# Re-timing the sum-of-squares work of the last x chunks against the weight splits in the first projection

A Trainium2 kernel in Tile, reviewed for correctness before it was run.

## The reference

~~~python
import jax, jax.numpy as jnp
from jax import lax
import numpy as np
D_MODEL = 2048
BATCH = 1
SEQ = 512
DEPTH = 1
N_HEADS = 8
N_KV_HEADS = 2
HEAD_DIM = 128
ATTN_WIDTH = N_HEADS * HEAD_DIM
KV_WIDTH = N_KV_HEADS * HEAD_DIM
Q_BLOCK = 128
ROPE_THETA = 10000.0
ROPE_PAIRS = HEAD_DIM // 4
GRID_W = 64
LRU_WIDTH = D_MODEL // 2
LRU_BLOCKS = 8
LRU_BW = LRU_WIDTH // LRU_BLOCKS
LRU_C = 8.0
CONV_W = 4
CONV_PAD = (2, 1)
MIX_WIDTH = ATTN_WIDTH + LRU_WIDTH
IN_WIDTH = ATTN_WIDTH + 2 * KV_WIDTH + ATTN_WIDTH + 2 * LRU_WIDTH
SPLITS = (ATTN_WIDTH,
          ATTN_WIDTH + KV_WIDTH,
          ATTN_WIDTH + 2 * KV_WIDTH,
          2 * ATTN_WIDTH + 2 * KV_WIDTH,
          2 * ATTN_WIDTH + 2 * KV_WIDTH + LRU_WIDTH)
EPS = 1e-6
kernel_name = "hymba_griffin_axialrope_hybrid_block"
def rms_norm(x, w):
    xf = x.astype(jnp.float32)
    y = xf * lax.rsqrt(jnp.mean(xf * xf, axis=-1, keepdims=True) + EPS)
    return (y * w.astype(jnp.float32)).astype(x.dtype)
def axial_rope_tables(seq_len):
    rows = seq_len // GRID_W
    row = jnp.repeat(jnp.arange(rows, dtype=jnp.float32), GRID_W)
    col = jnp.tile(jnp.arange(GRID_W, dtype=jnp.float32), rows)
    inv_freq = ROPE_THETA ** (-jnp.arange(ROPE_PAIRS, dtype=jnp.float32) / ROPE_PAIRS)
    ang_r = row[:, None] * inv_freq[None, :]
    ang_c = col[:, None] * inv_freq[None, :]
    return jnp.cos(ang_r), jnp.sin(ang_r), jnp.cos(ang_c), jnp.sin(ang_c)
def rope_half(x, cos, sin):
    c = cos[None, :, None, :]
    s = sin[None, :, None, :]
    x1, x2 = jnp.split(x, 2, axis=-1)
    return jnp.concatenate([x1 * c - x2 * s, x2 * c + x1 * s], axis=-1)
def apply_axial_rope(x, tables):
    cr, sr, cc, sc = tables
    xf = x.astype(jnp.float32)
    x_row, x_col = jnp.split(xf, 2, axis=-1)
    out = jnp.concatenate([rope_half(x_row, cr, sr), rope_half(x_col, cc, sc)], axis=-1)
    return out.astype(x.dtype)
def attention_group(q, k, v, q_norm_w, k_norm_w):
    B, S, _ = q.shape
    G = N_HEADS // N_KV_HEADS
    tables = axial_rope_tables(S)
    q = rms_norm(q.reshape(B, S, N_HEADS, HEAD_DIM), q_norm_w)
    k = rms_norm(k.reshape(B, S, N_KV_HEADS, HEAD_DIM), k_norm_w)
    q = apply_axial_rope(q, tables)
    k = apply_axial_rope(k, tables)
    v = v.reshape(B, S, N_KV_HEADS, HEAD_DIM)
    scale = HEAD_DIM ** -0.5
    nb = S // Q_BLOCK
    q_blocks = q.reshape(B, nb, Q_BLOCK, N_KV_HEADS, G, HEAD_DIM).transpose(1, 0, 3, 4, 2, 5)
    k_t = k.transpose(0, 2, 1, 3)
    v_t = v.transpose(0, 2, 1, 3)
    def block(qb):
        s = jnp.einsum('bkgqd,bksd->bkgqs', qb.astype(jnp.float32), k_t.astype(jnp.float32)) * scale
        p = jax.nn.softmax(s, axis=-1)
        return jnp.einsum('bkgqs,bksd->bkgqd', p, v_t.astype(jnp.float32)).astype(q.dtype)
    out = lax.map(block, q_blocks)
    return out.transpose(1, 0, 4, 2, 3, 5).reshape(B, S, ATTN_WIDTH)
def block_diag(x, w):
    B, S, _ = x.shape
    xb = x.reshape(B, S, LRU_BLOCKS, LRU_BW)
    return jnp.einsum('bsnc,ncd->bsnd', xb, w).reshape(B, S, LRU_WIDTH)
def linear_scan(a, b, reverse):
    def op(c1, c2):
        a1, b1 = c1
        a2, b2 = c2
        return a1 * a2, a2 * b1 + b2
    _, h = lax.associative_scan(op, (a, b), axis=1, reverse=reverse)
    return h
def rg_lru_direction(xf, wa, ba, wx, bx, lam, reverse):
    r = jax.nn.sigmoid(block_diag(xf, wa) + ba)
    i = jax.nn.sigmoid(block_diag(xf, wx) + bx)
    log_a = -LRU_C * r * jax.nn.softplus(-lam)
    a = jnp.exp(log_a)
    mult = jnp.sqrt(-jnp.expm1(2.0 * log_a))
    return linear_scan(a, mult * (i * xf), reverse)
def lru_group(xr, conv_w, conv_b, lru_wa, lru_ba, lru_wx, lru_bx, lru_lambda):
    xc = lax.conv_general_dilated(xr, conv_w.astype(xr.dtype), window_strides=(1,),
                                  padding=[CONV_PAD],
                                  dimension_numbers=('NWC', 'WIO', 'NWC'),
                                  feature_group_count=LRU_WIDTH) + conv_b
    xf = xc.astype(jnp.float32)
    h_fwd = rg_lru_direction(xf, lru_wa[0].astype(jnp.float32), lru_ba[0].astype(jnp.float32),
                             lru_wx[0].astype(jnp.float32), lru_bx[0].astype(jnp.float32),
                             lru_lambda[0].astype(jnp.float32), reverse=False)
    h_bwd = rg_lru_direction(xf, lru_wa[1].astype(jnp.float32), lru_ba[1].astype(jnp.float32),
                             lru_wx[1].astype(jnp.float32), lru_bx[1].astype(jnp.float32),
                             lru_lambda[1].astype(jnp.float32), reverse=True)
    return (h_fwd + h_bwd).astype(xr.dtype)
def setup_inputs(seed: int = 0) -> dict:
    key = jax.random.key(seed)
    ks = jax.random.split(key, 16)
    f32 = jnp.float32
    x = jax.random.normal(ks[0], (BATCH, SEQ, D_MODEL), f32)
    norm_w = 1.0 + 0.02 * jax.random.normal(ks[1], (D_MODEL,), f32)
    w_in = jax.random.normal(ks[2], (D_MODEL, IN_WIDTH), f32) * D_MODEL ** -0.5
    q_norm_w = 1.0 + 0.02 * jax.random.normal(ks[3], (HEAD_DIM,), f32)
    k_norm_w = 1.0 + 0.02 * jax.random.normal(ks[4], (HEAD_DIM,), f32)
    conv_w = jax.random.normal(ks[5], (CONV_W, 1, LRU_WIDTH), f32) * CONV_W ** -0.5
    conv_b = 0.01 * jax.random.normal(ks[6], (LRU_WIDTH,), f32)
    lru_wa = jax.random.normal(ks[7], (2, LRU_BLOCKS, LRU_BW, LRU_BW), f32) * LRU_BW ** -0.5
    lru_ba = 0.01 * jax.random.normal(ks[8], (2, LRU_WIDTH), f32)
    lru_wx = jax.random.normal(ks[9], (2, LRU_BLOCKS, LRU_BW, LRU_BW), f32) * LRU_BW ** -0.5
    lru_bx = 0.01 * jax.random.normal(ks[10], (2, LRU_WIDTH), f32)
    u = jax.random.uniform(ks[11], (2, LRU_WIDTH), f32, minval=0.9, maxval=0.999)
    a0 = u ** (1.0 / LRU_C)
    lru_lambda = jnp.log(a0) - jnp.log1p(-a0)
    attn_norm_w = 1.0 + 0.02 * jax.random.normal(ks[12], (ATTN_WIDTH,), f32)
    lru_norm_w = 1.0 + 0.02 * jax.random.normal(ks[13], (LRU_WIDTH,), f32)
    w_out = jax.random.normal(ks[14], (MIX_WIDTH, D_MODEL), f32) * MIX_WIDTH ** -0.5
    return {"x": x, "norm_w": norm_w, "w_in": w_in, "q_norm_w": q_norm_w, "k_norm_w": k_norm_w,
            "conv_w": conv_w, "conv_b": conv_b, "lru_wa": lru_wa, "lru_ba": lru_ba,
            "lru_wx": lru_wx, "lru_bx": lru_bx, "lru_lambda": lru_lambda,
            "attn_norm_w": attn_norm_w, "lru_norm_w": lru_norm_w, "w_out": w_out}
def hybrid_layer(x, norm_w, w_in, q_norm_w, k_norm_w, conv_w, conv_b, lru_wa, lru_ba, lru_wx,
                 lru_bx, lru_lambda, attn_norm_w, lru_norm_w, w_out):
    h = rms_norm(x, norm_w)
    proj = jnp.einsum('bsd,de->bse', h, w_in)
    q, k, v, g_attn, xr, g_lru = jnp.split(proj, SPLITS, axis=-1)
    attn_out = attention_group(q, k, v, q_norm_w, k_norm_w)
    lru_out = lru_group(xr, conv_w, conv_b, lru_wa, lru_ba, lru_wx, lru_bx, lru_lambda)
    mixed = jnp.concatenate([rms_norm(attn_out, attn_norm_w) * jax.nn.silu(g_attn),
                             rms_norm(lru_out, lru_norm_w) * jax.nn.silu(g_lru)], axis=-1)
    return x + jnp.einsum('bse,ed->bsd', mixed, w_out)
def reference(x, norm_w, w_in, q_norm_w, k_norm_w, conv_w, conv_b, lru_wa, lru_ba, lru_wx,
              lru_bx, lru_lambda, attn_norm_w, lru_norm_w, w_out):
    for _ in range(DEPTH):
        x = hybrid_layer(x, norm_w, w_in, q_norm_w, k_norm_w, conv_w, conv_b, lru_wa, lru_ba,
                         lru_wx, lru_bx, lru_lambda, attn_norm_w, lru_norm_w, w_out)
    return x
_drawn_inputs = setup_inputs
def setup_inputs(seed=0):
    import zlib
    import numpy as np
    out = dict(_drawn_inputs(seed))
    spreads = {}
    factors = {'norm_w': 3.044,
     'q_norm_w': 7.885,
     'k_norm_w': 7.817,
     'lru_ba': 54.462,
     'lru_bx': 42.226,
     'attn_norm_w': 31.492,
     'lru_norm_w': 29.702,
     'conv_b': 3.218}
    for name, (base, spread) in spreads.items():
        noise = np.random.default_rng([zlib.crc32(name.encode()), seed]).standard_normal(out[name].shape)
        drawn = base * np.exp(spread * noise) if base else spread * noise
        out[name] = __import__('jax').numpy.asarray(drawn.astype(out[name].dtype))
    for name, factor in factors.items():
        out[name] = (out[name] * factor).astype(out[name].dtype)
    return out
~~~

## The kernel before

This version passed the check below.

Parts that the change does not touch are left out, as marked.

~~~python
import itertools
from contextlib import ExitStack
import numpy as np
import concourse.bass as bass
import concourse.tile as tile
from concourse import mybir
from concourse._compat import with_exitstack
from concourse.masks import make_identity
F32 = mybir.dt.float32
F32R = mybir.dt.float32r
AF = mybir.ActivationFunctionType
ALU = mybir.AluOpType
AX = mybir.AxisListType
P = 128
SEQ = 512
DM = 2048
KT = DM // P
NT = SEQ // P
HD = 128
NH = 8
NKV = 2
G = NH // NKV
NB = 8
EPS = 1e-6
GRID_W = 64
ROPE_PAIRS = HD // 4
ROPE_THETA = 10000.0
LRU_K2, LRU_B4 = 12, 9
AHEAD = 600
SOON = 150
WARM, WARM2 = 11, 3
BEGIN, STEPS, LATE = 11, 2, 3
H = 256
B = 32
TURNED = 4
NQ = P // B
C_Q, C_K, C_GA, C_XR, C_GL = 0, 1024, 1536, 2560, 3584
R_CW, R_CB, R_BA, R_BX, R_LAM, R_AN, R_LN, R_END = 0, 32, 40, 56, 72, 88, 96, 104
# ... lines 39 to 59 left out
):
# ... lines 61 to 64 left out
    def opened(name, side):
        pools[name] = tc.alloc_tile_pool(name=name, bufs=1, side=side, reuse_waits="tile")
# ... lines 67 to 77 left out
    opened("pad", "right").tile([P, 8], F32, name="pad")
# ... lines 79 to 81 left out
    ps = ctx.enter_context(tc.tile_pool(name="ps", bufs=4, space=bass.MemoryType.PSUM))
    dram = ctx.enter_context(tc.tile_pool(name="dram", bufs=1, space=bass.MemoryType.DRAM))
# ... lines 84 to 87 left out
    def x2():
        return pools["xw"].tile([P, SEQ], F32R, tag="x2", bufs=32, name=nm("x2"))
    def k2(dt=F32, shape=(P, SEQ)):
        return pools["lru"].tile(list(shape), dt, tag="k2", bufs=LRU_K2, name=nm("k2"))
    def b4(dt=F32, shape=(P, 2, SEQ)):
        return pools["lru"].tile(list(shape), dt, tag="b4", bufs=LRU_B4, name=nm("b4"))
    def at(tag, bufs, shape, dt=F32):
        return pools["att"].tile([P, *shape], dt, tag=tag, bufs=bufs, name=nm(tag))
    def ev(dt=F32):
        for pool, n in (("lru", 4), ("qkv", 4), ("fin", 4)):
            if pool in pools:
                return pools[pool].tile([P, SEQ], dt, tag="ev", bufs=n, name=nm("ev"))
    def pj():
        return ps.tile([P, SEQ], F32, tag="pj", name=nm("pj"))
    def mm():
        return ps.tile([P, SEQ], F32, tag="mm", name=nm("mm"))
    def const(shape, name, dt=F32):
        return cp.tile(list(shape), dt, tag=name, name=name)
# ... lines 106 to 142 left out
    loads_done = {}
    def wraw(w, r0, c0, nk=1, queue=nc.sync):
        raw = wring.tile([P, 2, SEQ], F32, name=nm("wr"))
        src = w[r0 : r0 + 2 * P, c0 : c0 + SEQ].rearrange("(k p) e -> p k e", p=P)
        for k in range(nk):
            ks = slice(k * 2 // nk, (k + 1) * 2 // nk)
            loads_done[queue] = queue.dma_start(raw[:, ks, :], src[:, ks, :]).ins
            yield raw
    turn_of, split_done = [0], {}
    def wsplit(raw, k, copy=nc.scalar.copy):
        turn_of[0] += k
        pool = pools["wx" if "wx" in pools and turn_of[0] % 2 else "xw"]
        hi = pool.tile([P, SEQ], F32R, tag="wh", bufs=4, name=nm("wh"))
        lo = pool.tile([P, SEQ], F32R, tag="wl", bufs=4, name=nm("wl"))
        done = (
            copy(hi, raw[:, k, :]).ins,
            nc.vector.tensor_sub(lo, raw[:, k, :], f(hi)).ins,
        )
        split_done[-1] = split_done[turn_of[0] - k] = done
        return hi, lo
    def wload(w, r0, c0):
        with tc.high_priority(AHEAD):
            (raw,) = wraw(w, r0, c0)
            return [wsplit(raw, k) for k in range(2)]
    xh, xl = [None] * KT, [None] * KT
    ssq = const([P, NT, KT // 2], "ssq")
    highs, lows, x_parts = {}, {}, []
    def xload(c, nk=1):
        xc = b4(shape=(P, NT, 2 * P))
        for k in range(nk):
            ks = slice(k * 2 * P // nk, (k + 1) * 2 * P // nk)
            cs = slice(c * 2 * P + ks.start, c * 2 * P + ks.stop)
            nc.sync.dma_start(xc[:, :, ks], xf[:, cs].rearrange("(t p) d -> p t d", p=P))
            yield xc
    def behind(those):
        stack = ExitStack()
        for ins in those:
            stack.enter_context(tc.issue_after(ins))
        return stack
    def xturn(xc, kk, then=None, n=1):
        xh[kk], xl[kk] = x2(), x2()
        ks = slice(kk % 2 * P, (kk % 2 + 1) * P)
        parts_ = []
        for h in range(n):
            pt, w = mm(), SEQ // n
            for t in range(NT // n):
                nc.tensor.transpose(pt[:, t * P : (t + 1) * P], xc[:, h * NT // n + t, ks], ident)
            cols = slice(h * w, (h + 1) * w)
            with behind(split_done[-1] if kk > 3 else ()):
                highs[kk // 2] = nc.scalar.activation(
                    xh[kk][:, cols], pt[:, :w], AF.Identity, scale=nw[:, kk : kk + 1]
                ).ins
            parts_.append((pt[:, :w], cols))
        if then:
            then()
        for pt, cols in parts_:
            lows[kk // 2] = nc.vector.scalar_tensor_tensor(
                xl[kk][:, cols], pt, nw[:, kk : kk + 1], f(xh[kk][:, cols]),
                op0=ALU.mult, op1=ALU.subtract,
            ).ins
    def xsquare(xc, c):
        for t in range(NT):
            if c >= TURNED:
                nc.scalar.activation(
                    xc[:, t, :], xc[:, t, :], AF.Square, accum_out=ssq[:, t, c : c + 1]
                )
                continue
            nc.vector.scalar_tensor_tensor(
                xc[:, t, :], xc[:, t, :], 1.0, xc[:, t, :], op0=ALU.mult, op1=ALU.mult,
                accum_out=ssq[:, t, c : c + 1],
            )
    def blocks(u, t, src):
        return nc.vector.transpose(
            u[:, :, :, t, :].rearrange("p b k r -> p k b r"),
            src.rearrange("p (k b c) -> p k b c", k=2, c=B),
        ).ins
    def put_aside(u, tag, bufs):
        aside_ = dram.tile([P, NQ, 2 * SEQ // NQ], F32, name=nm(tag), tag=tag, bufs=bufs)
        nc.sync.dma_start(aside_, u.rearrange("p b k t r -> p b (k t r)"))
        return aside_
    def bring_back(to, aside_):
        src = aside_.rearrange("(i c) b x -> b c i x", c=B)
        for b in range(NQ):
            nc.sync.dma_start(
                to[b * B : (b + 1) * B].rearrange("p i k t r -> p i (k t r)"), src[b]
            )
    def carry(to, u):
        def at_(v, b):
            return v[b * B : (b + 1) * B]
        for d in range(1, NQ):
            for b in range(NQ):
                i = (b + d) % NQ
                nc.gpsimd.dma_start(at_(to, b)[:, i], at_(u, i)[:, b])
        with behind(split_done[2]):
            for b in range(NQ):
                nc.scalar.copy(at_(to, b)[:, b], at_(u, b)[:, b])
    def in_order(v):
        return v.rearrange("p (t i r) -> p i t r", t=NT, i=NQ)
    raw_x, blocked = {}, {}
    def lows_of(c):
        w3_low = split_done.get(3, ())[-1:]
        return {4: (), 5: (lows.get(2),), 6: (*w3_low, blocked.get(5)), 7: w3_low}[c]
    def xchunk(c):
        with tc.high_priority(AHEAD):
            (xc,) = xload(c)
        yield
        if c < TURNED:
            with tc.high_priority(AHEAD):
                for k in range(2):
                    xturn(xc, 2 * c + k)
            if c == 2:
                yield
            with behind(split_done[2][1:] if c == 2 else ()):
                xsquare(xc, c)
            yield
            return
        u, back = (
            ring.tile([P, NQ, 2, NT, B], F32, name=nm("xu")) for ring in (aring, hring)
        )
        raw_x[c] = xc
        with tc.high_priority(AHEAD), behind(lows_of(c)):
            for t in range(NT):
                blocked[c] = blocks(u, t, xc[:, t, :])
        yield
        with tc.high_priority(AHEAD):
            if c == TURNED:
                carry(back, u)
            else:
                there = put_aside(u, "xd", KT // 2 - TURNED - 1)
                yield
                bring_back(back, there)
        if c == TURNED:
            with tc.issue_after(highs[c - 1]):
                xsquare(xc, c)
        yield
        with tc.high_priority(AHEAD), behind(
            (*split_done[-1], blocked[TURNED + 1]) if c == TURNED else split_done[-1]
        ):
            for k in range(2):
                kk = 2 * c + k
                xh[kk], xl[kk] = x2(), x2()
                hi, lo = (in_order(v) for v in (xh[kk], xl[kk]))
                v = back[:, :, k]
                nc.gpsimd.tensor_scalar_mul(v, v, nw[:, kk : kk + 1])
                x_parts[:] = nc.scalar.copy(hi, v).ins, nc.vector.tensor_sub(lo, v, f(hi)).ins
        for n in {5: (5, 6), 6: (7,)}.get(c, ()):
            with behind(x_parts[:1]):
                xsquare(raw_x[n], n)
        yield
    last_pool = [None]
    def rsqrt_mean(dst, src, n, width):
        nc.gpsimd.tensor_scalar(dst, src, 1.0 / n, EPS, op0=ALU.mult, op1=ALU.add)
        last_pool[0] = nc.gpsimd.tensor_tensor(dst, dst, nhalf[:, :width], op=ALU.pow).ins
    rstd = const([P, NT], "rstd")
    rbc = const([P, SEQ], "rbc")
    def rows(dst, col, dg):
        shape = [P, NT, P]
        part = [const([P, NT], nm("part")) for _ in range(2)]
        parts = [dg() for _ in part]
        nc.vector.tensor_copy(part[0].bitcast(F32R), col)
        nc.vector.tensor_sub(part[1], col, part[0])
        for c, d in zip(part, parts):
            nc.vector.tensor_mul(
                d, ident[:, None, :].broadcast_to(shape), c[:, :, None].broadcast_to(shape)
            )
        yield
        pb = mm()
        for k, d in enumerate(parts):
            d = d.rearrange("p t q -> p (t q)")
            nc.tensor.matmul(pb, ones_r, d, start=k == 0, stop=k == 1)
        nc.vector.tensor_copy(dst, pb)
        yield
    def xstats():
        s = const([P, NT], "xsum")
        nc.vector.reduce_sum(s, ssq, axis=AX.X)
        rsqrt_mean(rstd, s, DM, NT)
        yield from rows(rbc, rstd, lambda: k2(F32R, (P, NT, P)))
    def proj_feat(c0, acc, first=None, given={}, take=None):
        acc += [pj() for _ in range(4)]
        for c in range(KT // 2):
            if c < 2 and first:
                for k, (wh, wl) in enumerate(given.get(c, first)):
                    for j, (w, x_) in enumerate(((wh, xh), (wl, xh), (wh, xl))):
                        for e in range(4):
                            nc.tensor.matmul(
                                acc[e], w[:, e * P : (e + 1) * P], x_[2 * c + k],
                                start=c == k == j == 0, stop=False,
                            )
                            if (j, e) in ((1, 1), (2, 3)):
                                yield c, 2 * k + j - 1
                        if c == k == j == 0:
                            yield None
                continue
            if take:
                ws = take()
            else:
                ws = given[c] if c in given else wload(w_in, c * 2 * P, c0)
            for e in range(4):
                es = slice(e * P, (e + 1) * P)
                for k, (wh, wl) in enumerate(ws):
                    kk = 2 * c + k
                    mm3(acc[e], wh[:, es], wl[:, es], xh[kk], xl[kk], kk == 0, kk == KT - 1)
                yield c, e
    def tok_block(acc, w, r0, c0, lh, ll, nk):
        acc += [pj() for _ in range(NT)]
        for c in range(nk // 2):
            ws = wload(w, r0 + c * 2 * P, c0)
            for t in range(NT):
                ts_ = slice(t * P, (t + 1) * P)
                for k, (wh, wl) in enumerate(ws):
                    kk = 2 * c + k
                    mm3(acc[t], lh[kk][:, ts_], ll[kk][:, ts_], wh, wl, kk == 0, kk == nk - 1)
                yield c, t
    def proj_tok(c0, acc):
        yield from tok_block(acc, w_in, 0, c0, xh, xl, KT)
    def weave(fill, chain):
        for n in chain:
            for _ in range(n):
                next(fill, None)
    def drain(fill):
        for _ in fill:
            pass
    c1 = const([P, 2 * NB], "c1")
    c2 = const([P, 2 * NB], "c2")
    def lru_consts():
        lam = vec[:, R_LAM : R_LAM + 2 * NB]
        w = 2 * NB
        a, y, s, s2, acc = (const([P, w], f"lc{j}") for j in range(5))
        nc.vector.tensor_scalar(a, lam, -1.0, None, op0=ALU.mult)
        nc.vector.tensor_tensor(a, a, lam, op=ALU.max)
        nc.scalar.activation(y, a, AF.Exp, scale=-1.0)
        nc.vector.tensor_scalar(s, y, 2.0, None, op0=ALU.add)
        nc.vector.reciprocal(s, s)
        nc.vector.tensor_mul(s, s, y)
        nc.vector.tensor_mul(s2, s, s)
        nc.vector.tensor_scalar(acc, s2, 1.0 / 17, 1.0 / 15, op0=ALU.mult, op1=ALU.add)
        for j in (13, 11, 9, 7, 5, 3, 1):
            nc.vector.tensor_mul(acc, acc, s2)
            nc.vector.tensor_scalar(acc, acc, 1.0 / j, None, op0=ALU.add)
        nc.vector.tensor_mul(acc, acc, s)
        nc.vector.tensor_scalar(a, lam, -1.0, 0.0, op0=ALU.mult, op1=ALU.max)
        nc.vector.scalar_tensor_tensor(a, acc, 2.0, a, op0=ALU.mult, op1=ALU.add)
        nc.vector.tensor_scalar(c1, a, -8.0, None, op0=ALU.mult)
        nc.vector.tensor_scalar(c2, a, -4.0, None, op0=ALU.mult)
    hp, ap_ = [None] * (NB // 2), [None] * (NH // 2)
    sums = {}
    def evac_bc(acc, first=()):
        res = []
        with tc.high_priority():
            for n, a in enumerate(acc):
                e = ev()
                with behind(first if n else ()):
                    nc.vector.tensor_mul(e, a, rbc)
                res.append(e)
        return res
    def lru_half(half, acc):
        grs = []
        for n in range(4 * half, 4 * half + 4):
            gr = k2(shape=(P, 4, P))
            with tc.high_priority(AHEAD):
                for k, w in ((0, lru_wa), (2, lru_wx)):
                    with tc.issue_after(loads_done["lru"]):
                        loads_done["lru"] = nc.sync.dma_start(
                            gr[:, k : k + 2, :], w[:, n].rearrange("d c e -> c d e")
                        ).ins
            grs.append(gr)
        xrs = evac_bc(acc)
        for b in range(0, 4, 2):
            bs = slice(b, b + 2)
            steps = ((6, 4, 8, 4), (10, 5, 8, 5))[half][bs]
            yield from lru_pair(4 * half + b, xrs[bs], grs[bs], steps, 99 if half and b else 0)
    def lru_pair(n0, xrs, grs, steps, rest):
        xcs, cs, rs, is_, ths = [], [], [], [], []
        for n, xr, gr in zip((n0, n0 + 1), xrs, grs):
            with tc.high_priority(AHEAD // 2):
                gh, gl = k2(F32R, (P, 4, P)), k2(F32R, (P, 4, P))
                nc.scalar.copy(gh, gr)
                nc.vector.tensor_sub(gl, gr, f(gh))
                xc = k2()
                xcs.append(xc)
                nc.scalar.activation(
                    xc, xr, AF.Identity, bias=v1(R_CB + n), scale=v1(R_CW + 2 * NB + n)
                )
                for j, o in ((0, -2), (1, -1), (3, 1)):
                    d0, d1 = max(0, -o), SEQ - max(0, o)
                    nc.vector.scalar_tensor_tensor(
                        xc[:, d0:d1], xr[:, d0 + o : d1 + o], v1(R_CW + j * NB + n),
                        xc[:, d0:d1], op0=ALU.mult, op1=ALU.add,
                    )
                ch, cl = k2(F32R), k2(F32R)
                nc.scalar.copy(ch, xc)
                nc.vector.tensor_sub(cl, xc, f(ch))
# ... lines 435 to 464 left out
        for b, n in enumerate((n0, n0 + 1)):
# ... lines 466 to 473 left out
            if b == 0:
                hp[n // 2] = hring.tile([P, 2, SEQ], F32, name=nm("hs"))
            nc.vector.tensor_add(hp[n // 2][:, b, :], i[:, 0, :], i[:, 1, :])
    def lru_squares():
        hsum = pools["rot"].tile([P, 2, SEQ], F32, tag="hsum", name="hsum")
        nc.scalar.activation(hsum, hp[0], AF.Square)
        for pair in hp[1:]:
            yield 2
            sq = pools["rot"].tile([P, 2, SEQ], F32, tag="hsq", bufs=1, name=nm("hsq"))
# ... lines 483 to 486 left out
    def rope_consts():
        rq, rk = (pools["rope"].tile([P, NT, 2, HD], F32, name=n, tag=n) for n in ("rq", "rk"))
# ... lines 489 to 510 left out
    def norm_rope(es, nh, tab):
        es = [e[:, : nh * HD].rearrange("p (h d) -> p h d", d=HD) for e in es]
        rs = []
        for e in es:
            r = pools["rot"].tile([P, nh], F32, tag=f"rr{nh}", bufs=NT, name=nm("rr"))
            for h in range(nh):
                sq = pools["rot"].tile([P, HD], F32, tag="sh", bufs=1, name=nm("sh"))
# ... lines 518 to 520 left out
        for t, (e, r) in enumerate(zip(es, rs)):
            sq = pools["rot"].tile([P, nh, HD], F32, tag="sq", bufs=2, name=nm("sq"))
# ... lines 523 to 537 left out
    def sent(es, nh, *us):
        us = us or [
            pools["rot"].tile([P, NQ, 2, NT, B], F32, tag="uq", bufs=2, name=nm("uq"))
# ... lines 541 to 547 left out
    def landed(aside_):
        to = pools["qkv"].tile([P, NQ, 2, NT, B], F32, tag="lq", bufs=2, name=nm("lq"))
# ... lines 550 to 555 left out
    def kv(es):
# ... lines 557 to 559 left out
        for t in range(NT):
            vv = es[t][:, NKV * HD :]
            vt = pools["qkv"].tile([P, 2, NKV * HD], F32R, tag="v", bufs=NT, name=nm("v"))
# ... lines 563 to 570 left out
        for h in range(NKV):
            yield (12, 4)[h]
            kt = pools["qkv"].tile([P, 2, SEQ], F32R, tag="kt", bufs=NKV, name=nm("kt"))
            kth[h], ktl[h] = kt[:, 0, :], kt[:, 1, :]
            those = split_head(pair, h, kth[h], ktl[h])
        parts = halved(
            sums["l"],
            lambda: pools["rope"].tile([P, SEQ], F32R, tag="kv", bufs=NT, name=nm("kv")),
# ... lines 579 to 606 left out
    def moved(turned_, half, his):
        aside_ = dram.tile([P, NQ, NT * H // NQ], F32, name=nm("pd"), tag="pd", bufs=2 * NH)
# ... lines 609 to 621 left out
    def values(h, hi, lo):
# ... lines 623 to 630 left out
        if h % 2 == 0:
            ap_[h // 2] = aring.tile([P, 2, SEQ], F32, name=nm("av"))
# ... lines 633 to 694 left out
    def fin_s(shape=(P, SEQ), dt=F32):
        return pools["fin"].tile(list(shape), dt, tag="s", bufs=2, name=nm("s"))
    eps = const([P, 48], "eps")
    nc.gpsimd.memset(eps, EPS)
    def halved(src, tile_of, those=()):
        hi, lo = tile_of(), tile_of()
        with behind(those):
            nc.scalar.copy(hi, src)
            nc.vector.tensor_sub(lo, src, f(hi))
        return hi, lo
    def spread(dst, parts, n, those=()):
# ... lines 706 to 709 left out
        for t in range(NT):
            ts_ = slice(t * P, (t + 1) * P)
            with behind(those):
                nc.vector.reciprocal(dst[:, ts_], dst[:, ts_])
    gbc = const([P, SEQ], "gbc")
# ... lines 715 to 717 left out
    NP = DM // (2 * P)
    tokens = [slice(t * P, (t + 1) * P) for t in range(NT)]
    def seven(pair, hi, lo):
        src = pair.rearrange("p k (j e) -> p (k j) e", e=H)
        res = pools["fin"].tile([P, 4, H], F32, tag="t4", bufs=2, name=nm("t4"))
# ... lines 723 to 729 left out
    def kept(pool, i):
        return [
            pools[pool].tile([P, 7, H], F32R, tag=f"{t}{i}", bufs=1, name=nm(t))
# ... lines 733 to 735 left out
    def split(*blocks):
        i = split_of[0] % 4
        split_of[0] += 1
        hi, lo = (
            pools["out" if i else "fin"].tile([P, 2, SEQ], F32R, tag=f"{t}{i}", bufs=1, name=nm(t))
# ... lines 741 to 749 left out
    t1, t2, t4, t30, t31 = (
        dram.tile([NP, P, SEQ + 16], F32, name=t, tag=t)[:, :, :SEQ]
# ... lines 752 to 787 left out
    def in_wr(n=2):
        return wring.tile([P, n, SEQ], F32, name=nm("wr"))
    def in_av(n=2):
        return aring.tile([P, n, SEQ], F32, name=nm("wr"))
    def in_kept(tag):
        return lambda: pools["out"].tile([P, 2, SEQ], F32, tag=tag, bufs=1, name=nm("wr"))
    def in_fin(tag, bufs, n):
        return pools["fin"].tile([P, n, SEQ], F32, tag=tag, bufs=bufs, name=nm("wr"))
# ... lines 796 to 843 left out
    def outputs(work):
# ... lines 845 to 861 left out
                    )
        def banks(*kinds):
            return [[kind() for _ in range(2)] for kind in kinds]
        with tc.high_priority(SOON):
            for u in (0, 1, 0, 0, 1):
                feed(u)
        next(work)
        feed(1)
        next(work)
        feed(2)
        for g in range(2):
            xs = [
                pools["out"].tile([P, NT, SEQ], F32, tag=t, bufs=1, name=nm(t))
                for t in ("xt", "cb")
            ]
            def leave(t, j, queue, e0=0, e1=SEQ):
                c0 = (2 * g + j) * SEQ
                queue.dma_start(of[tokens[t], c0 + e0 : c0 + e1], xs[j][:, t, e0:e1])
            def last(t0, j, acc, ss=range(2), e0=0, e1=SEQ):
                for s in ss:
                    to = xs[j][:, t0 + s, e0:e1]
                    nc.vector.tensor_add(to, to, acc[s][:, e0:e1])
                    queue = nc.scalar if e1 < SEQ else nc.sync
                    leave(t0 + s, j, queue if g else nc.gpsimd, e0, e1)
            p1, q5, q6, q7 = banks(*((mm, mm, pj, pj), (pj, mm, mm, pj))[g])
            for i in range(NP):
                u = 16 * g + i
                xb, yb = parts[u]
                product(p1, i, P1, xb, 1)
                if i < NP - 1:
                    product(q5, i, Q5, xb, 0)
                    next(work, None)
                    feed(u + 2)
                    product(q6, i, Q6, yb, 0)
                    product(q7, i, Q7, yb, 1)
                    feed(u + 2)
                    feed(u + 3)
                    continue
                for s in range(2):
                    nc.scalar.copy(xs[1][:, 2 + s], p1[s])
                product(q6, i, Q6, yb, 0)
                for s in range(2):
                    nc.vector.tensor_sub(xs[1][:, s], xs[1][:, 2 + s], q6[s])
                product(q5, i, Q5, xb, 0)
                for s in range(2):
                    nc.vector.tensor_sub(xs[0][:, 2 + s], q5[s], xs[1][:, s])
                feed(u + 2)
                product(q7, i, Q7, yb, 1)
                for s in range(2):
                    nc.vector.tensor_add(xs[0][:, s], q7[s], xs[0][:, 2 + s])
                feed(u + 2)
                for s in range(2):
                    nc.vector.tensor_sub(xs[1][:, s], xs[1][:, s], q7[s])
                feed(u + 3)
            def residual(m, j):
                xr = in_av() if g else in_fin("t4", 2, 2)
                c0 = (2 * g + j) * SEQ
                nc.gpsimd.dma_start(
                    xr,
                    xf[2 * m * P : 2 * (m + 1) * P, c0 : c0 + SEQ].rearrange("(t p) e -> p t e", p=P),
                )
                yield
                to = xs[j][:, 2 * m : 2 * m + 2]
                nc.vector.tensor_add(to, to, xr)
                if (m, j) == (0, 0):
                    for t in range(2):
                        leave(t, 0, nc.gpsimd)
                yield
            rs = [residual(n // 2, n % 2) for n in range(4)]
            next(rs[0]), next(rs[1])
            q3, p2, q4 = banks(*((mm, mm, pj), (pj, mm, mm))[g])
            takes = ((q3, Q3, 0, 0), (p2, P2, 0, 1), (q4, Q4, 1, 0))
            ends = ((2, 0), (2, 1), (0, 1))
            added = (2, 3, 4, 5) if g else (2, 3, 5, 6)
            for i in range(NP - 2 * g):
                u = 16 * g + NP + i
                for (dst, k, b, n), (t0, j) in zip(takes, ends):
                    if g and i == NP - 3 and k == Q4:
                        product(dst, i, k, parts[u][b], n, (0,))
                        product(dst, i, k, parts[u][b], n, (1,), ends_=(0, i))
                        nc.vector.tensor_add(xs[j][:, t0 + 1], xs[j][:, t0 + 1], dst[1])
                    else:
                        product(dst, i, k, parts[u][b], n)
                    if i == NP - 1:
                        last(t0, j, dst)
                    if k == P2:
                        if i in added:
                            next(rs[added.index(i)])
                        if i in (2, 3):
                            next(rs[i])
                        feed(u + 2)
                feed(u + 2)
                feed(u + 3)
        for (dst, k, b, n), (t0, j) in zip(takes, ends):
            pieces = [(dst, (0, 1), 0, SEQ, (0, NP - 1))]
            if k == Q4:
                pieces = [(dst, (0,), 0, SEQ, (0, NP - 1))] + [
                    ((None, pj()), (1,), e0, e0 + H, (NP - 2, NP - 1)) for e0 in (0, H)
                ]
            for to, ss, e0, e1, ends_ in pieces:
                for i in (NP - 2, NP - 1):
                    product(to, i, k, parts[24 + i][b], n, ss, slice(e0, e1), ends_)
                last(t0, j, to, ss, e0, e1)
    ctx.enter_context(tc.manual_schedule(engines={mybir.EngineType.PE}))
    a1, a2, a3, a4, a5 = [], [], [], [], []
    warm, wv = mm(), ones.bitcast(mybir.dt.bfloat16)
    def busy(n):
        for _ in range(n):
            nc.tensor.matmul(warm[:, : 2 * P], wv[:, :P], wv, start=True, stop=True)
    opened("rope", "left")
    busy(WARM)
    s1 = ExitStack()
    s1.enter_context(tc.manual_schedule(engines={mybir.EngineType.SP}))
    s2 = ExitStack()
    s2.enter_context(
        tc.manual_schedule(engines={mybir.EngineType.Activation, mybir.EngineType.DVE})
    )
    given = {}
    with tc.high_priority():
        xs, ws = xload(0, 2), wraw(w_in, 0, C_XR, 2)
        nc.scalar.dma_start(nw_st, norm_w.rearrange("(k p) -> k p", p=P))
        xc, raw = next(xs), next(ws)
        next(xs), next(ws)
        table = const([P, 1], "table")
        nc.scalar.activation(table, ones[:, :1], AF.Exp)
        first = []
        def split_first():
            first.append(wsplit(raw, 0, nc.vector.tensor_copy))
        columns(nw, nw_st)
        xturn(xc, 0, split_first, 2)
        busy(WARM2)
    stats = xstats()
    chunks = [xchunk(c) for c in range(1, KT // 2)]
    raws = {}
    def fetch_x(c):
        with tc.high_priority(AHEAD):
            (raws[c],) = wraw(w_in, c * 2 * P, C_XR)
    def split_x(c):
        with tc.high_priority(AHEAD), behind(x_parts):
            given[c] = [wsplit(raws[c], k) for k in range(2)]
    moves = {
        None: "x1", (0, 2): "x1 x2 x4",
        (1, 0): "w2 x3 x4 x5", (1, 1): "x2", (1, 2): "w3 s2 x2", (1, 3): "x3",
        (2, 0): "x6 w4 x4", (2, 1): "x5 x5", (2, 2): "x7", (2, 3): "s3 x4",
        (3, 0): "x6 x5 x6 w5", (3, 1): "x7 x6", (3, 2): "w6 x7", (3, 3): "s4 x5",
        (4, 0): "x7 w7", (4, 3): "s5 x6",
        (5, 3): "s6 x7", (6, 3): "s7",
    }
    def move(step):
        for name in moves.get(step, "").split():
            n = int(name[1])
            if name[0] == "x":
                next(chunks[n - 1])
            else:
                (fetch_x if name[0] == "w" else split_x)(n)
    for step in proj_feat(C_XR, a1, first, given):
        if step is None:
            with tc.high_priority():
                first.append(wsplit(raw, 1, nc.vector.tensor_copy))
                xturn(xc, 1)
            xsquare(xc, 0)
            move(None)
            given[1] = wload(w_in, 2 * P, C_XR)
            continue
        c, e = step
        move(step)
        if (c, e) == (1, 2):
            s2.close()
        if (c, e) == (4, 2):
            with tc.high_priority(AHEAD):
                vec_load()
        if (c, e) == (7, 1):
            columns(vec, vec_st)
        if (c, e) in ((4, 3), (KT // 2 - 1, 0)):
            with tc.high_priority(AHEAD), tc.issue_after(split_done[-1][1]):
                next(stats)
    s1.close()
    last_x = loads_done["lru"] = loads_done[nc.sync]
    lru_consts()
    fill = proj_feat(C_XR + SEQ, a2)
    wsums = itertools.chain(first_sums(), more_sums())
    def with_sums(fill, n, first=0, end=999):
        for k, _ in enumerate(fill):
            if first <= k < end and (k - first) % n == 0:
                next(wsums, None)
            yield
    fill = with_sums(fill, 8, 16)
    weave(fill, lru_half(0, a1))
    drain(fill)
    rq, rk = rope_consts()
    kvs = []
    def kv_proj():
        yield from proj_tok(C_K, a3)
        kvs.extend(
            evac_tok(
                a3, lambda: pools["rope"].tile([P, SEQ], F32, tag="kv", bufs=NT, name=nm("kv"))
            )
        )
    weave(with_sums(kv_proj(), 8), lru_half(1, a2))
    closed("lru")
    opened("rot", "left")
    opened("qkv", "right")
    def q_proj(c0, acc):
        yield from proj_tok(c0, acc)
        rot[:] = norm_rope(evac_tok(acc, ev), G, rq)
    def both():
        yield from q_proj(C_Q, a4)
        drain(sent(rot, G))
        yield from q_proj(C_Q + SEQ, a5)
    fill = with_sums(both(), 3)
    weave(fill, kv(kvs))
    drain(fill)
    closed("rot", "rope", "wx")
    sums["a"] = const([P, SEQ], "asum")
    opened("att", "right")
    for shape, tag, bufs in (
        ([P, SEQ], "p", 3),
        ([P, 2, SEQ], "q", 2),
        ([P, NQ, NT, 2, B], "u", 4),
        ([P, NT, 2, NQ, H // NQ], "ph", 1),
        ([P, NT, 2, NQ, H // NQ], "pl", 1),
        ([P, NQ, NT, H // NQ], "pt", 2),
        ([P, 32], "pad", 1),
    ):
        pools["att"].tile(shape, F32, tag=tag, bufs=bufs, name=nm(tag))
    late = []
    chunks_ = iter(
        [(c * 2 * P, c0) for c0 in (C_GL, C_GL + SEQ, C_GA, C_GA + SEQ) for c in range(KT // 2)]
    )
    fetched = []
    def fetch():
        for at_ in itertools.islice(chunks_, 1):
            fetched.append(wload(w_in, *at_))
    def take():
        fetch()
        return fetched.pop(0)
    def gates():
        todo = iter(())
        for n, (c0, row) in enumerate(((C_GL, R_LN), (C_GL + SEQ, R_LN + 4), (C_GA, R_AN))):
            acc, wait = [], 0
            for k, _ in enumerate(proj_feat(c0, acc, take=take)):
                if n == 0 and k >= 16 and k % 4 == 0:
                    normed(hp[k // 4 - 4])
                if wait == 0:
                    wait = next(todo, 99)
                wait -= 1
                yield
            evacs = evac_bc(acc, summed)
            if n < 2:
                todo = gate(evacs, hp[2 * n : 2 * n + 2], row, None)
            else:
                late.extend(evacs)
    for _ in range(3):
        fetch()
    for _ in range(2):
        next_pair()
    fill = with_sums(gates(), 2)
    with tc.manual_schedule(engines={mybir.EngineType.SP}):
        weave(fill, attention())
    closed("att", "qkv")
    opened("fin", "right")
    for shape, tag, bufs in (
        [([P, 2, SEQ], t + "0", 1) for t in ("wh", "wl")]
        + [([P, SEQ], "s", 2), ([P, SEQ], "ev", 4)]
        + [([P, 7, H], f"{t}{i}", 1) for i in (3, 2, 1, 0) for t in ("mh", "ml")]
        + [([P, 4, H], "t4", 2)]
    ):
        pools["fin"].tile(shape, F32, tag=tag, bufs=bufs, name=nm(tag))
    mixed = [[(NH + 2 * q) * P, None] for q in range(4)] + [[2 * q * P, None] for q in range(4)]
    def build(i, pair, parts):
        mixed[i][1] = parts
        seven(pair, *parts)
    for q in range(4):
        build(q, hp[q], kept("fin", q))
    drain(fill)
    def later():
        with tc.high_priority():
            parts = halved(sums["a"], lambda: fin_s(dt=F32R))
        yield 2
        with tc.high_priority():
            spread(gbc, parts, NH * HD, split_done[turn_of[0] - 2][1:])
        yield 4
        for pair in ap_[:2]:
            normed(pair)
        yield 4
        todo = gate(late, ap_[:2], R_AN, fin_s)
        for _ in range(3):
            yield next(todo)
        build(4, ap_[0], [hring.tile([P, 7, H], F32R, name=nm(t)) for t in ("mh", "ml")])
        yield from todo
        for pair in ap_[2:]:
            normed(pair)
# ... lines 1154 to 1164 left out
    ):
        pools["out"].tile(shape, F32, tag=tag, bufs=1, name=nm(tag))
# ... lines 1167 to 1180 left out
    E = mybir.EngineType
# ... lines 1182 to 1196 left out
_INS = [
# ... lines 1198 to 1200 left out
def kernel(**inputs):
# ... lines 1202 to 1206 left out
    for name, a in given + [("rope", _rope_table())]:
        arrays[f"in_{name}_dram"] = a
        args.append(
            nc.dram_tensor(
# ... lines 1211 to 1213 left out
    args.append(nc.dram_tensor("out_0_dram", (1, SEQ, DM), F32, kind="ExternalOutput").ap())
# ... lines 1215 to 1219 left out
~~~

## The change

The squares of x chunks 5, 6 and 7 run on the Scalar engine and feed the RMS statistics, while that engine also rounds the weights the first projection is waiting for. The change gives `xchunk` a separate stage for these squares, so that they are issued at a later projection step than the turned x tiles. Each group is ordered behind the Scalar copy of that step's weight split (`split_done[c][:1]`) rather than behind the x copy. The `moves` table gains one extra `x5` and one extra `x6` to drive the new stage.

~~~diff
--- before.py
+++ after.py
@@ -284,10 +284,11 @@
                 hi, lo = (in_order(v) for v in (xh[kk], xl[kk]))
                 v = back[:, :, k]
                 nc.gpsimd.tensor_scalar_mul(v, v, nw[:, kk : kk + 1])
                 x_parts[:] = nc.scalar.copy(hi, v).ins, nc.vector.tensor_sub(lo, v, f(hi)).ins
+        yield
         for n in {5: (5, 6), 6: (7,)}.get(c, ()):
-            with behind(x_parts[:1]):
+            with behind(split_done[c][:1]):
                 xsquare(raw_x[n], n)
         yield
     last_pool = [None]
     def rsqrt_mean(dst, src, n, width):
@@ -1003,10 +1004,10 @@
         None: "x1", (0, 2): "x1 x2 x4",
         (1, 0): "w2 x3 x4 x5", (1, 1): "x2", (1, 2): "w3 s2 x2", (1, 3): "x3",
         (2, 0): "x6 w4 x4", (2, 1): "x5 x5", (2, 2): "x7", (2, 3): "s3 x4",
         (3, 0): "x6 x5 x6 w5", (3, 1): "x7 x6", (3, 2): "w6 x7", (3, 3): "s4 x5",
-        (4, 0): "x7 w7", (4, 3): "s5 x6",
-        (5, 3): "s6 x7", (6, 3): "s7",
+        (4, 0): "x7 w7", (4, 3): "s5 x5 x6",
+        (5, 3): "s6 x6 x7", (6, 3): "s7",
     }
     def move(step):
         for name in moves.get(step, "").split():
             n = int(name[1])
~~~

## The check

The check is the build for the chip, then a run in the instruction-level simulator with its race detector on. The run must end, and the outputs must be finite and agree with the reference within bounds. The ways it can end:

A. it passes
B. a data race: two accesses to the same memory (SBUF, PSUM or DRAM) that nothing orders, a PSUM bank conflict among them
C. a semaphore race: a wait that different increments can meet, or an increment or clear that is not ordered with a wait and can change what the wait sees
D. deadlock or hang: instructions wait on each other for ever, whether the build finds the cycle, the simulator stops, or the run times out
E. NaN or inf turns up in an output or on the way
F. wrong values: finite, but they differ from the reference by more than the check allows
G. a read of memory that was never written or still holds another tile's data, or an access out of bounds
H. the build refuses the kernel: no space, an operand or instruction that the hardware rules do not allow, or a check of the builder such as low-precision accumulation
I. the chip stops the program with an error

## The review, before the run

**Generator trips.** With the new `yield`, chunk 4 has five stages and chunks 5 to 7 have six. Counting the `moves` entries gives x1 2, x2 3, x3 2, x4 4, x5 6, x6 6 and x7 5. No generator is advanced past its end, so `next(chunks[n - 1])` raises no StopIteration. The last stage of chunks 4 and 7 is empty, so never reaching it loses nothing.

**Keys of `split_done`.** `wsplit` stores under `turn_of[0] - k`. The pairs are split in the order first, `given[1]`, s2 to s7, so key c belongs to chunk c. In "s5 x5 x6", s5 runs before x5 asks for `split_done[5]`. In "s6 x6 x7", s6 runs before x6 asks for `split_done[6]`. Both keys exist, and element 0 is a Scalar copy on the same engine as the squares, so the order edge takes effect.

**Raw x buffers.** Squares overwrite `raw_x[n]` in place. Eight chunk loads fit in the nine `b4` slots, and the transposes read `xc` in an earlier stage. `raw_x[7]` is set at (3, 1). Holding chunks 5 to 7 a little longer is safe.

**Queues and PE.** The moved code issues only Scalar instructions. The manual SP and PE orders are unchanged, and no new semaphore or PSUM tile appears.

**Reader of `ssq`.** This place deserves the least trust. `ssq` is `const([P, NT, KT // 2], "ssq")`, four tokens by eight chunk columns. Each `xsquare(xc, c)` writes column c through `accum_out=ssq[:, t, c : c + 1]`. The reader is the first stage of `xstats`: `nc.vector.reduce_sum(s, ssq, axis=AX.X)`, over all eight columns.

That stage is traced by `if (c, e) in ((4, 3), (KT // 2 - 1, 0))`, straight after `move(step)`. The change leaves this condition alone.

- Before: (3, 3) ran x5's fifth stage and traced squares 5 and 6. (4, 3) ran x6's fifth stage and traced square 7. All eight columns had a writer when `next(stats)` ran in that same step.
- After: at (4, 3), "s5 x5 x6" runs x5's sixth stage, which traces squares 5 and 6. It then runs only x6's **fifth** stage, which does the multiply and split and stops at the new `yield`. Square 7 belongs to x6's sixth stage, at (5, 3).

So `reduce_sum` is traced with columns 0 to 6 written and column 7 without a writer: 28 of 32 values per partition. Dependencies follow trace order, so the later square 7 becomes a write after this read and must wait for it. No reordering can put it first. `tc.issue_after(split_done[-1][1])` orders the reduction only behind a Vector weight split, so it does not help.

No visible line initialises `ssq`. It is a constant tile with its own space, so column 7 holds the simulator's NaN fill. If the read were allowed, `s`, `rstd` and `rbc` would become NaN, and `evac_bc` would spread it into the projections that it multiplies by `rbc`. The second stage of `xstats`, at (7, 0), does not repeat the reduction.

**Race or deadlock.** The reduction waits on squares 5 and 6, which wait on split 5. Square 7 waits on the reduction and on split 6. There is no cycle, and the overlap on `ssq` is tracked, so neither a race nor a hang comes first.

**Numerics.** The arithmetic is unchanged. A finite wrong result would need column 7 to hold finite leftovers.

The remaining doubt is the label: the unwritten read itself, or the NaN it brings.

Chances: A 3%, B 2%, C 1%, D 3%, E 36%, F 4%, G 48%, H 2%, I 1%.

Forecast: G

## The result

The version read memory that it had not written, or went out of bounds.

~~~text
RuntimeError: Attempt to read data for sbuf tensor ssq_97 (id: 14) accessed memory that's partially uninitialized
~~~

## The repair

A later version passed the same check. Against the failing version:

~~~diff
--- before.py
+++ after.py
@@ -1027,19 +1027,19 @@
         c, e = step
         move(step)
         if (c, e) == (1, 2):
             s2.close()
         if (c, e) == (4, 2):
             with tc.high_priority(AHEAD):
                 vec_load()
         if (c, e) == (7, 1):
             columns(vec, vec_st)
-        if (c, e) in ((4, 3), (KT // 2 - 1, 0)):
+        if (c, e) in ((5, 3), (KT // 2 - 1, 0)):
             with tc.high_priority(AHEAD), tc.issue_after(split_done[-1][1]):
                 next(stats)
     s1.close()
     last_x = loads_done["lru"] = loads_done[nc.sync]
     lru_consts()
     fill = proj_feat(C_XR + SEQ, a2)
     wsums = itertools.chain(first_sums(), more_sums())
     def with_sums(fill, n, first=0, end=999):
         for k, _ in enumerate(fill):
~~~

## Why

**The fault.** `ssq` is declared as `const([P, NT, KT // 2], "ssq")`, which holds four tokens by eight chunk columns, or 32 values per partition. Each `xsquare(xc, c)` writes only column c of `ssq`, through `accum_out=ssq[:, t, c : c + 1]`. The first stage of `xstats` reads all eight columns with `nc.vector.reduce_sum(s, ssq, axis=AX.X)`. It is traced by `next(stats)`, right after `move(step)`, at step (4, 3).

The change put a bare `yield` in `xchunk` between the multiply-and-split and the squares. In the generators of chunks 5 and 6, which trace the squares of chunks 5 to 7, the squares thereby moved from the fifth stage to the sixth.

The advances of chunk 6 in `moves` are one at (2, 0), two at (3, 0), one at (3, 1), one at (4, 3) and one at (5, 3). The table `{5: (5, 6), 6: (7,)}` makes chunk 6's generator responsible for the squares of chunk 7.

- Before the change, the fifth advance, at (4, 3), traced square 7. The reduction followed in the same step, so all eight columns had writers.
- After the change, the fifth advance stops at the new `yield`. Square 7 is traced at the sixth advance, at (5, 3), after the reduction.

Chunk 5's sixth advance is the extra `x5` at (4, 3). Squares 5 and 6 are therefore still traced in time, and only column 7 is missing.

At the reduction, 28 of the 32 values per partition have been written. No printed line initialises the rest. The tool names `ssq_97` and says "partially uninitialized", which fits.

The scheduler could not rescue this. Dependencies follow the order in which the code traces accesses, so square 7 is a write after the reduction's read and has to wait for it. `tc.issue_after(split_done[-1][1])` only places the reduction behind a Vector weight split and says nothing about square 7.

**The repair.** One line changes: the condition becomes `if (c, e) in ((5, 3), (KT // 2 - 1, 0)):`. At (5, 3), `move(step)` first runs "s6 x6 x7", and that `x6` is the sixth advance, which traces square 7. `next(stats)` comes after it in the same step, so every column has a writer before `reduce_sum` is traced, and the read waits on real writes.

This is a cure and does not merely silence the check: nothing is filled in, and the sum now contains all eight chunks. The second `next(stats)`, at (7, 0), is untouched. It produces `rbc`, which `evac_bc` reads only after the loop.

The new `yield`, the switch to `behind(split_done[c][:1])` and the extra `x5` and `x6` all stay in the repaired version, which passed. The delayed squares are therefore not what the check refused; the fault was that their reader was not moved with them.

**Not settled.** The message names neither the instruction nor the bytes. That the reader is `reduce_sum` and the gap is column 7 comes from counting stages, and the one-line repair agrees with it. Whether the failing version would also have produced NaN outputs was not run, because the simulator stopped at the read.

## On a chip

Yes, by the code: the reduction would add whatever bytes stood in column 7 of `ssq`, so `rstd` and `rbc` would be wrong unless those bytes happened to be the sums that square 7 yields, and `evac_bc` multiplies projection results by `rbc`. Square 7 would arrive after the sum had been taken. No chip run is shown, and no skill page says what unwritten SBUF holds, so the size of the error is open.

## The review in hindsight

The review found the fault and chose the right letter. The deciding step was to count generator advances against stages, "It then runs only x6's **fifth** stage", and to set that against the unchanged condition at (4, 3). It also closed the escape route by noting that a later write to `ssq` becomes a write after the read.

One point it left uncertain is the label, 48% for G against 36% for E. The review left open whether the read itself or the NaN behind it would be reported first. The run shows the simulator refusing the read even though most of the tile had been written.

## What to carry to other kernels

When work inside a generator moves past a new `yield`, recount the advances and find the step at which each write is now traced. Then check every reader that is traced by a separate condition, since it does not move along with the writer. An accumulator filled one column at a time needs all its columns traced before the reduction over it: a write traced later is ordered after the read and cannot fill the gap.
